# A change to a kernel

A Trainium2 kernel in Tile. Each change is traced through the code before it is run; then its result is given, and at the end why.

## The inputs

From the reference program:

~~~python
D_MODEL = 1024
BATCH = 1
SEQ = 256
DEPTH = 1
D_MIX = D_MODEL
ATT_HEADS = 8
HEAD_DIM = 64
D_ATT = ATT_HEADS * HEAD_DIM
D_CONV = D_MIX - D_ATT
DILATED_PATTERNS = ((128, 1), (512, 4), (2048, 16))
ROPE_THETA = 500000.0
ROT_DIM = HEAD_DIM // 4
CONV_WIDTH = 31
N_MEM = 256
XATT_HEADS = 4
XATT_HEAD_DIM = D_MODEL // XATT_HEADS
D_FF = 4 * D_MODEL
D_IN = 3 * D_ATT + 2 * D_CONV
EPS = 1e-6
NEG_INF = -1e30
DEPTH_2 = 2
D_MIX_2 = D_MODEL
DN_HEADS = 6
DN_WIDTH = DN_HEADS * HEAD_DIM
FX_HEADS = 6
FX_WIDTH = FX_HEADS * HEAD_DIM
POOL_GROUPS = 4
POOL_WIDTH = D_MIX_2 - DN_WIDTH - FX_WIDTH
POOL_GROUP_DIM = POOL_WIDTH // POOL_GROUPS
POOL_WINDOWS = (2, 4, 8, 16)
CONV_WIDTH_2 = 4
DN_CHUNK = 64
FX_BLOCK = 128
D_FF_2 = 2816
N_EXPERTS = 8
TOP_K = 2
D_FF_EXPERT = 1536
N_DENSE = (DEPTH_2 + 1) // 2
N_MOE = DEPTH_2 // 2
N_IN = 4 * DN_WIDTH + 2 * DN_HEADS + 3 * FX_WIDTH + FX_HEADS + POOL_WIDTH
F32 = jnp.float32
_drawn_inputs = setup_inputs
def setup_inputs(seed=0):
    out = dict(first_inputs(seed))
    for name, value in second_inputs(seed + 1).items():
        if name != "x":
            out[name + "_2"] = value
    return out
def setup_inputs(seed=0):
    import zlib
    import numpy as np
    out = dict(_drawn_inputs(seed))
    spreads = {}
    factors = {'norm_mix_g': 3.899,
     'conv_ln_g': 3.298,
     'conv_ln_b': 3.757,
     'norm_x_g': 8.0,
     'norm_mem_g': 8.0,
     'dn_onorm_2': 2.81,
     'fx_qnorm_2': 4.902,
     'fx_knorm_2': 7.517,
     'norm_mlp_g': 3.104}
    for name, (base, spread) in spreads.items():
        noise = np.random.default_rng([zlib.crc32(name.encode()), seed]).standard_normal(out[name].shape)
        drawn = base * np.exp(spread * noise) if base else spread * noise
        out[name] = __import__('jax').numpy.asarray(drawn.astype(out[name].dtype))
    for name, factor in factors.items():
        out[name] = (out[name] * factor).astype(out[name].dtype)
    return out
~~~

## The kernel

This version passes the check below. Parts that the changes do not touch are left out, as marked.

~~~python
import math
import numpy as np
import concourse.bass as bass
import concourse.tile as tile
from concourse import mybir
F32 = mybir.dt.float32
F32R = mybir.dt.float32r
I32 = mybir.dt.int32
AF = mybir.ActivationFunctionType
ALU = mybir.AluOpType
AX = mybir.AxisListType
PSUM = bass.MemoryType.PSUM
P = 128
T = 256
D = 1024
KD = D // P
NH1 = 8
HD = 64
NF1 = 32
XH = 4
NH2 = 6
NP2 = NH2 // 2
DF2 = 2816
NF2 = DF2 // P
NE = 8
DFE = 1536
NFE = DFE // P
CW = 31
EPS = 1e-6
BIG = 1e30
BLK = 8
def _sections():
    secs = []
    def stat(sec, name, idx, nts, nk, korder=None):
        secs.append((sec, [(name, idx, k, [(c * P, P)]) for c in nts for k in (korder or range(nk))]))
    def mov(sec, name, idx, c0, n, width, nk):
        secs.append((sec, [(name, idx, k, [(c0 + j * width, width)]) for j in range(n) for k in range(nk)]))
    ag = [c for i in range(4) for c in (12 + i, 16 + i)]
    stat("ag", "w_in", (0,), ag, KD)
    mov("v", "w_in", (0,), 1024, 1, 512, KD)
    stat("qk", "w_in", (0,), [c for i in range(4) for c in (i, 4 + i)], KD)
    stat("xk", "w_xk", (0,), range(8), KD)
    mov("xv", "w_xv", (0,), 0, 2, 512, KD)
    stat("wo", "w_out", (0,), range(8), KD)
    stat("xq", "w_xq", (0,), range(8), KD)
    stat("xo", "w_xo", (0,), range(8), KD)
    stat("up", "w_up", (0,), range(NF1), KD)
    stat("down", "w_down", (0,), range(8), NF1)
    for l in range(2):
        s = str(l)
        abf = [(1536, 6), (None, 26), (1542, 6), (None, 26), (2700, 6), (None, 58)]
        secs.append(("abf" + s, [("w_in_2", (l,), k, abf) for k in range(KD)]))
        off = {"dq": 0, "dk": 384, "dv": 768, "dz": 1152, "fq": 1548, "fk": 1932, "fv": 2316, "pl": 2706}
        for n, cnt in (("dk", 3), ("dq", 3), ("fq", 3), ("fk", 3), ("dv", 3), ("dz", 3)):
            secs.append((n + s, [("w_in_2", (l,), k, [(off[n] + c * P, P)]) for c in range(cnt) for k in range(KD)]))
        mov("fv" + s, "w_in_2", (l,), off["fv"], 1, 384, KD)
        secs.append(("pl" + s, [("w_in_2", (l,), k, [(off["pl"] + c * P, P)]) for c in range(2) for k in range(KD)]))
        stat("wo" + s, "w_out_2", (l,), range(8), KD)
        if l == 0:
            secs.append(("ffn", [(n, (0,), k, [(c * P, P)]) for c in range(NF2)
                                 for n in ("ffn_gate_2", "ffn_up_2") for k in range(KD)]))
            stat("fd", "ffn_down_2", (0,), range(8), NF2)
    for e in range(NE):
        secs.append((f"eg{e}", [(n, (0, e), k, [(c * 512, 512)]) for c in range(3)
                                for n in ("moe_gate_2", "moe_up_2") for k in range(KD)]))
        mov(f"ed{e}", "moe_down_2", (0, e), 0, 2, 512, NFE)
    return secs
def _plan():
    blocks, where, total = [], {}, 0
    cur, off = None, 0
    for sec, units in _sections():
# ... lines 72 to 74 left out
        for u in units:
# ... lines 76 to 79 left out
            cur.append(u)
            lst.append((len(blocks) - 1, off, w))
            off += w
        where[sec] = lst
# ... lines 84 to 91 left out
def _pack_weights(inp):
    blocks, _, info, total = _plan()
    flat = np.zeros(total, np.float32)
    for b, (o, wd) in zip(blocks, info):
        dst = flat[o:o + wd * P].reshape(P, wd)
        c = 0
        for name, idx, k, segs in b:
            src = inp[name][idx][k * P:(k + 1) * P]
            for c0, n in segs:
                if c0 is not None:
                    dst[:, c:c + n] = src[:, c0:c0 + n]
                c += n
    return flat
def _fm(v):
    return np.ascontiguousarray(v.reshape(-1, P).T)
def _bc(v):
    return np.broadcast_to(v.reshape(1, -1), (P, v.size))
def _param_cols():
    cols = [("mixg", 8), ("xg", 8), ("memg", 8), ("mlpg", 8), ("fing", 8),
            ("cb", 4), ("clg", 4), ("clb", 4), ("cw", 4 * CW)]
    for l in range(2):
        cols += [(f"n1{l}", 8), (f"n2{l}", 8), (f"dc{l}", 36), (f"on{l}", 1), (f"fq{l}", 1), (f"fk{l}", 1),
                 (f"ps{l}", 2), (f"pw{l}", 128), (f"dt{l}", 6), (f"al{l}", 6), (f"fb{l}", 6)]
    cols += [("rt", 64), ("n2b", D)]
    off, o = {}, 0
    for n, w in cols:
        off[n] = (o, w)
        o += w
    return off, o
# ... lines 121 to 123 left out
    def put(name, v):
        o, w = off[name]
        a[:, o:o + w] = v
# ... lines 127 to 151 left out
NBR = 18 + 768
def _const_cols():
    cols = [("qc", 256), ("qs", 256), ("kc", 256), ("ks", 256), ("lm", 512), ("id", 128), ("tri", 256), ("dm", 128),
            ("tu", 128), ("su", 128), ("io", 256), ("md", 128), ("mt", 128), ("eye", 256), ("rc", 512), ("lt", 64)]
    cols += [("br", 18 + 768)]
    off, o = {}, 0
    for n, w in cols:
        off[n] = (o, w)
        o += w
    return off, o
# ... lines 162 to 164 left out
    def put(name, v):
        o, w = off[name]
        a[:, o:o + w] = v
# ... lines 168 to 184 left out
    cnt = np.zeros((T, T))
# ... lines 186 to 200 left out
    one = np.zeros((P, 18))
# ... lines 202 to 216 left out
class _Stream:
    def __init__(self, nc, dram, raws, hi, lo, piece=1024):
        _, self.where, self.info, _ = _plan()
        self.nc, self.dram, self.raws, self.pools, self.piece = nc, dram, raws, (hi, lo), piece
        self.n, self.tiles, self.tag = 0, {}, ""
    def load(self, b):
# ... lines 223 to 226 left out
        raw = ring.tile([P, BLK * P], F32, tag="raw", name=f"raw{self.tag}{b}")
        hi = self.pools[0].tile([P, BLK * P], F32R, tag="whi", name=f"whi{self.tag}{b}")
        lo = self.pools[1].tile([P, BLK * P], F32R, tag="wlo", name=f"wlo{self.tag}{b}")
# ... lines 230 to 234 left out
        self.tiles[b] = (hi, lo)
    def take(self, sec):
        for b, o, w in self.where[sec]:
            if b not in self.tiles:
                self.load(b)
            hi, lo = self.tiles[b]
            yield hi[:, o:o + w], lo[:, o:o + w]
def emit(tc, xT, memT, wts, params, consts, out, tap=None):
# ... lines 243 to 245 left out
    def pool(name, bufs=1, space=None, st=None):
        kw = {} if space is None else {"space": space}
        return (st or es).enter_context(tc.tile_pool(name=name, bufs=bufs, **kw))
# ... lines 249 to 253 left out
    psD = pool("psD", 3, PSUM)
    psF = pool("psF", 2, PSUM)
    uid = [0]
    def nm(s):
        uid[0] += 1
        return f"{s}_{uid[0]}"
    def tl(p, shape, tag, dt=F32, bufs=None):
        kw = {} if bufs is None else {"bufs": bufs}
        return p.tile(shape, dt, tag=tag, name=nm(tag), **kw)
    def bank(which=None):
        return tl(which or psD, [P, 512], "bank")
    V, S, G, PE = nc.vector, nc.scalar, nc.gpsimd, nc.tensor
    def mm(o, l, r, start=True, stop=True, **kw):
        PE.matmul(o, l, r, start=start, stop=stop, **kw)
    sets = {"E": "exp_and_others", "L": "natural_log_exp_and_others", "S": "silu_and_others"}
# ... lines 269 to 271 left out
    def act_set(new):
        if acts["set"] == new:
            return
        pre = S.preload_act_table_set(sets[new]).ins
        for name in acts["used"]:
            tc.add_manual_dep(pre, name, order, reason="table set")
        acts.update(set=new, pre=pre, used=[])
    def actv(o, i, func, **kw):
        need = serves.get(func)
        if need and (acts["set"] or "-") not in need:
            act_set(need[-1])
        ins = S.activation(o, i, func, **kw).ins
        if need and not acts.get("off"):
            tc.add_manual_dep(ins, acts["pre"].name, order, reason="table set")
            acts["used"].append(ins.name)
    def tt(o, a, b, op, eng=None):
        (eng or V).tensor_tensor(out=o, in0=a, in1=b, op=op)
    def stt(o, a, s, b, op0, op1):
        V.scalar_tensor_tensor(out=o, in0=a, scalar=s, in1=b, op0=op0, op1=op1)
    def ttr(o, a, b, op0, op1, init, acc):
        V.tensor_tensor_reduce(out=o, in0=a, in1=b, op0=op0, op1=op1, scale=1.0, scalar=init, accum_out=acc)
# ... lines 293 to 295 left out
    pm = cp.tile([P, pn], F32, name="pm")
    cn -= NBR
    cs = cp.tile([P, cn - NC1], F32, name="cs")
    br = cp.tile([64, NBR], F32R, name="br")
    cs1 = [None]
    def pr(name, a=0, n=None):
        o, w = poff[name]
        return pm[:, o + a:o + (w if n is None else a + n)]
    def cst(name, a=0, n=None):
        o, w = coff[name]
        buf = cs1[0] if o < NC1 else cs
        o -= 0 if o < NC1 else NC1
        return buf[:, o + a:o + (w if n is None else a + n)]
    W = _Stream(nc, wts, [wraw], whi, wlo)
# ... lines 310 to 319 left out
    ones = cp.tile([P, P], F32, name="ones")
    G.memset(ones, 1.0)
    bones = cp.tile([P, P], F32, name="bones")
# ... lines 323 to 325 left out
    pz = [cp.tile([P, 4, P], F32, name=f"pz{c}") for c in range(3)]
    for t in pz:
        G.memset(t, 0.0)
    eps = cp.tile([P, 1], F32, name="eps")
    G.memset(eps, EPS)
    ln8 = cp.tile([P, 1], F32, name="ln8")
    G.memset(ln8, -math.log(8.0))
    ident = cst("id")
    def split(src, hi, lo):
        S.copy(hi, src)
        tt(lo, src, hi.bitcast(F32), ALU.subtract)
    def rsqrt_from(ps, scale, n, tag="rs", bias=None, bufs=3):
        w = tl(sm, [P, n], "lnt" if n == T else "lns")
        actv(w, ps, AF.Ln, bias=eps, scale=scale)
        r = tl(sm, [P, n], tag, bufs=bufs)
        actv(r, w, AF.Exp, bias=0.0 if bias is None else bias, scale=-0.5)
        return r
    def to_cols(r):
        ps = bank(psF)
        for t in range(2):
            PE.transpose(ps[:, t * P:(t + 1) * P], r[:, t * P:(t + 1) * P], ident)
        c = tl(sm, [P, 2], "rcol", bufs=2)
        V.tensor_copy(c, ps[:, 0:T:P])
        return c
    class Norm:
        def __init__(self, g, pe=False):
            self.g, self.pe = g, bank(psF) if pe else None
            self.hi, self.lo, self.acc = [None] * KD, [None] * KD, None
        def chunk(self, c, src, extra=None):
            if c % 2 == 0:
                self.two = [tl(act, [P, 2 * T], f"x{n}{c // 2}", F32R) for n in ("hi", "lo")]
# ... lines 357 to 367 left out
            else:
                a = tl(sm, [P, T], "sqa", bufs=2)
                tt(a, self.acc, sq, ALU.add)
                self.acc = a
        def finish(self, cols=False):
            ps = self.pe
            if ps is None:
                ps = bank(psF)
                mm(ps[:, :T], ones, self.acc)
            self.rstd = rsqrt_from(ps[:, :T], 1.0 / D, T, "rstd", bufs=2)
        def cols(self):
            self.rcol = to_cols(self.rstd)
        def col(self, t):
            return self.rcol[:, t:t + 1]
    def dense_s(sec, hi, lo, nk, evac, nts, hook=None, it=None):
        it = it or W.take(sec)
        for nt in nts:
            ps = bank(psA)[:, :T]
            for k in range(nk):
                wh, wl = next(it)
                mm(ps, wh, hi[k], k == 0, False)
                mm(ps, wh, lo[k], False, False)
                mm(ps, wl, hi[k], False, k == nk - 1)
            evac(nt, ps)
            if hook:
                hook()
        return it
    def dense_m(sec, hi, lo, nk, width, evac, n, hook=None):
        it = W.take(sec)
        for j in range(n):
            pss = [bank(psA), bank(psA)]
            for k in range(nk):
                wh, wl = next(it)
                for t in range(2):
                    ps, sl = pss[t][:, :width], slice(t * P, (t + 1) * P)
                    mm(ps, hi[k][:, sl], wh, k == 0, False)
                    mm(ps, lo[k][:, sl], wh, False, False)
                    mm(ps, hi[k][:, sl], wl, False, k == nk - 1)
            for t in range(2):
                evac(j, t, pss[t][:, :width])
            if hook:
                hook()
    def mids(p, n):
        return ([tl(p, [P, T], f"mhi{c}", F32R) for c in range(n)],
                [tl(p, [P, T], f"mlo{c}", F32R) for c in range(n)])
# ... lines 413 to 415 left out
    with ExitStack() as st:
        at = pool("b1", 1, st=st)
        cs1[0] = at.tile([P, NC1], F32, name="cs1")
# ... lines 419 to 427 left out
        def ev_ag(nt, ps):
            c = nt // 2
            if nt % 2 == 0:
                a = tl(at, [P, T], "ahalf", bufs=2)
                stt(a, ps, 0.5, n1.rstd, ALU.mult, ALU.mult)
                ahalf[c] = a
            else:
                g = tl(at, [P, T], "gate", bufs=2)
                tt(g, ps, n1.rstd, ALU.mult)
                th = tl(at, [P, T], "gth", bufs=2)
                actv(th, g, AF.Tanh, scale=0.5)
                stt(upad[c][:, 15:15 + T], th, 1.0, ahalf[c], ALU.add, ALU.mult)
# ... lines 440 to 442 left out
        brf = at.tile([64, NBR], F32, name="brf")
# ... lines 444 to 447 left out
        def conv_steps():
            for c in range(4):
                a = cacc[c]
                for i in range(CW):
                    wcol = pr("cw", c * CW + i, 1)
                    src = upad[c][:, i:i + T]
                    if i == 0:
                        S.activation(a, src, AF.Identity, bias=pr("cb", c, 1), scale=wcol)
                    else:
                        stt(a, src, wcol, a, ALU.mult, ALU.add)
                    yield
        conv = conv_steps()
        def conv_hook(n=5):
            for _ in range(n):
                if next(conv, "end") == "end":
                    return
        n1.cols()
        vtok = [tl(at, [P, 512], f"vtok{t}") for t in range(2)]
        def ev_v(j, t, ps):
            S.activation(vtok[t], ps, AF.Copy, scale=n1.col(t))
# ... lines 468 to 529 left out
        def ev_xk(nt, ps):
            tt(xk[nt], ps, nmem.rstd, ALU.mult)
        def ev_xv(j, t, ps):
            S.activation(xv[t][:, j * 512:(j + 1) * 512], ps, AF.Copy, scale=nmem.col(t))
# ... lines 534 to 536 left out
        ps = bank()
# ... lines 538 to 546 left out
        ps = bank()
# ... lines 548 to 561 left out
    def residual_dense(sec, hi, lo, nk, norm):
        def ev(nt, ps):
            tt(h[nt], ps, h[nt], ALU.add)
            if norm is not None:
                norm.chunk(nt, h[nt])
        dense_s(sec, hi, lo, nk, ev, range(8))
# ... lines 568 to 573 left out
    with ExitStack() as st:
        at = pool("b1x", 1, st=st)
        xq = [tl(at, [P, T], f"xq{c}") for c in range(8)]
        mhi, mlo = mids(at, 8)
        def ev_xq(nt, ps):
            tt(xq[nt], ps, nx.rstd, ALU.mult)
        itq = W.take("xq")
        for hd in range(XH):
# ... lines 582 to 602 left out
            po = bank()
            for dc in range(2):
                for kt_ in range(2):
                    mm(po[:, dc * T:(dc + 1) * T], xv[kt_][:, (2 * hd + dc) * P:(2 * hd + dc + 1) * P],
                       pt[:, kt_ * T:(kt_ + 1) * T], kt_ == 0, kt_ == 1)
            for dc in range(2):
                split(po[:, dc * T:(dc + 1) * T], mhi[2 * hd + dc], mlo[2 * hd + dc])
        nmlp = Norm(lambda c: pr("mlpg", c, 1))
        residual_dense("xo", mhi, mlo, KD, nmlp)
    st1.close()
# ... lines 613 to 615 left out
    gg = cp.tile([P, 8], F32, name="gg")
    tt(gg, pr("fing"), pr("n10"), ALU.mult)
    with ExitStack() as st:
        at = pool("b1m", 1, st=st)
        uhi = [tl(at, [P, T], f"uhi{c}", F32R) for c in range(NF1)]
        ulo = [tl(at, [P, T], f"ulo{c}", F32R) for c in range(NF1)]
        r2 = tl(at, [P, T], "r2")
        tt(r2, nmlp.rstd, nmlp.rstd, ALU.mult)
        def ev_up(nt, ps):
            r = tl(at, [P, T], "relu", bufs=2)
            S.activation(r, ps, AF.Relu)
            v = tl(at, [P, T], "relu2", bufs=2)
            tt(v, r, r, ALU.mult)
            split(v, uhi[nt], ulo[nt])
        dense_s("up", nmlp.hi, nmlp.lo, KD, ev_up, range(NF1))
        nfin = Norm(lambda c: gg[:, c:c + 1])
        facc = [None]
        def ev_down(nt, ps):
            t = h[nt]
            tmp = tl(sm, [P, T], "rs", bufs=3)
            tt(tmp, ps, r2, ALU.mult)
            tt(t, tmp, h[nt], ALU.add)
            nfin.chunk(nt, t)
            sq = tl(sm, [P, T], "sq", bufs=3)
            S.activation(sq, t, AF.Square, scale=pr("fing", nt, 1))
            if facc[0] is None:
                facc[0] = sq
            else:
                a = tl(sm, [P, T], "fsa", bufs=2)
                tt(a, facc[0], sq, ALU.add)
                facc[0] = a
        dense_s("down", uhi, ulo, NF1, ev_down, range(8))
    nfin.finish()
    ps = bank()
    mm(ps[:, :T], ones, facc[0])
    fr2 = tl(sm, [P, T], "fr2", bufs=1)
    tt(fr2, nfin.rstd, nfin.rstd, ALU.mult)
    tt(fr2, ps[:, :T], fr2, ALU.mult)
    rx = rsqrt_from(fr2, 1.0 / D, T)
    rfin = nfin.rstd
    rin = tl(sm, [P, T], "rin", bufs=1)
    tt(rin, rx, rfin, ALU.mult)
    for c in range(KD):
        stt(h[c], h[c], pr("fing", c, 1), rfin, ALU.mult, ALU.mult)
    if tap and tap("x1", h):
        return es.close()
    nrm = nfin
    nrm.rstd = rin
    nrm.cols()
    def mixer(l, norm2):
        s = str(l)
        hi, lo, rstd = nrm.hi, nrm.lo, nrm.rstd
        with ExitStack() as st:
            dn = pool("dn" + s, 1, st=st)
            dr = pool("dr" + s, 1, bass.MemoryType.DRAM, st=st)
            dd = dr.tile([12, P * 129], F32, name="dd" + s)
            dz = dr.tile([96, 256], F32, name="dz" + s)
            mhi, mlo = [None] * 8, [None] * 8
            def mid(c, th, tlo):
                mhi[c] = tl(dn, [P, T], th, F32R)
                mlo[c] = tl(dn, [P, T], tlo, F32R)
                return mhi[c], mlo[c]
            def t2(tag, shape=None, dt=F32, bufs=1):
                return tl(dn, shape or [P, T], tag, dt, bufs)
            abf = t2("cva", bufs=2)
            def ev_abf(nt, ps):
                tt(abf, ps, rstd, ALU.mult)
            dense_s("abf" + s, hi, lo, KD, ev_abf, (0,))
            ps = bank()
            for t in range(2):
                PE.transpose(ps[:, t * P:(t + 1) * P], abf[:, t * P:(t + 1) * P], ident)
            pt = ps[:, :T].rearrange("p (t f) -> p t f", t=2)
            def b3(ap, n=6):
                return ap.unsqueeze(1).to_broadcast([P, 2, n])
            xa = t2("ga0", [P, 2, 12])
            rt = t2("rt", [P, 2, 18])
            rhl = t2("rhl", [P, 2, 64])
            G.memset(rhl, 0.0)
            tt(xa[:, :, 0:6], pt[:, :, 0:6], b3(pr("dt" + s)), ALU.add)
            stt(xa[:, :, 6:12], pt[:, :, 64:70], -1.0, b3(pr("fb" + s)), ALU.mult, ALU.subtract)
            eb = t2("geb", [P, 2, 6])
            actv(eb, pt[:, :, 32:38], AF.Exp, scale=-1.0)
            V.tensor_scalar_add(eb, eb, 1.0)
            V.reciprocal(rt[:, :, 0:6], eb)
            ax = t2("ga1", [P, 2, 12])
            stt(ax, xa, -1.0, xa, ALU.mult, ALU.max)
            ex = t2("ga2", [P, 2, 12])
            actv(ex, ax, AF.Exp, scale=-1.0)
            u1 = t2("ga3", [P, 2, 12])
            V.tensor_scalar_add(u1, ex, 1.0)
            lg = t2("ga4", [P, 2, 12])
            actv(lg, u1, AF.Ln)
            nd = t2("ga5", [P, 2, 12])
            stt(nd, u1, -1.0, ex, ALU.add, ALU.subtract)
            V.reciprocal(u1, u1)
            tt(nd, nd, u1, ALU.mult)
            tt(lg, lg, nd, ALU.subtract)
            stt(lg, xa, 0.0, lg, ALU.max, ALU.add)
            ea = t2("gea", [P, 6])
            actv(ea, pr("al" + s), AF.Exp)
            gl = t2("gl", [P, 2, 12])
            stt(gl[:, :, 0:6], lg[:, :, 0:6], -1.0, b3(ea), ALU.mult, ALU.mult)
            V.tensor_scalar_mul(gl[:, :, 6:12], lg[:, :, 6:12], -1.0)
            ps = bank()
            mm(ps[:, 0:12], cst("tu"), gl[:, 0, :])
            mm(ps[:, 12:24], cst("tu"), gl[:, 1, :], True, False)
            mm(ps[:, 18:24], ones, gl[:, 0, 6:12], False, True)
            mm(ps[:, 24:30], ones, gl[:, 0, 0:6])
            V.tensor_copy(rt[:, :, 6:18], ps[:, 0:24].rearrange("p (t f) -> p t f", t=2))
            kdf = t2("kdf", [P, 6])
            tt(kdf, ps[:, 24:30], rt[:, 0, 6:12], ALU.subtract)
            actv(kdf, kdf, AF.Exp)
            rhi = rhl[:, :, 0:18]
            S.copy(rhi.bitcast(F32R), rt)
            tt(rhl[:, :, 32:50].bitcast(F32R), rt, rhi, ALU.subtract)
            ps = bank()
            for t in range(2):
                PE.transpose(ps[:64, t * P:(t + 1) * P], rhl[:, t, :], ident)
            rows = t2("rows", [64, T], F32R)
            V.tensor_copy(rows, ps[:64, :T])
            def spread(o, i):
                mm(o, br[:, i:i + 1].to_broadcast([64, P]), rows)
            cwh = t2("cwh", [P, 36])
            V.tensor_scalar_mul(cwh, pr("dc" + s), 0.5)
            ypads = [t2(f"ypad{i}", [P, T + 3]) for i in range(2)]
            for y in ypads:
                G.memset(y[:, 0:3], 0.0)
            ncv = [0]
            def conv_silu(ci, ps, dst):
                y = ypads[ncv[0] % 2]
                ncv[0] += 1
                tt(y[:, 3:], ps, rstd, ALU.mult)
                a = t2("cva", bufs=2)
                S.activation(a, y[:, 0:T], AF.Copy, scale=cwh[:, 4 * ci:4 * ci + 1])
                for i in range(1, 4):
                    stt(a, y[:, i:i + T], cwh[:, 4 * ci + i:4 * ci + i + 1], a, ALU.mult, ALU.add)
                th = t2("cvt", bufs=2)
                actv(th, a, AF.Tanh)
                stt(dst, th, 1.0, a, ALU.add, ALU.mult)
            def rn_of(src, scale, psp, tag, bias=None):
                sq = t2(tag, bufs=2)
                S.activation(sq, src, AF.Square)
                ps = bank(psp)
                mm(ps[:, :T], bones, sq)
                return rsqrt_from(ps[:, :T], scale, T, "rs", bias)
            kT = [t2(f"kT{c}") for c in range(3)]
            kbq = [t2(f"kbq{c}", [P, 2, 2, P]) for c in range(3)]
            vT = [t2(f"vT{c}") for c in range(3)]
            v3 = lambda a: a.rearrange("p (n t) -> p n t", n=2)
            act_set("E")
            dense_s("dk" + s, hi, lo, KD, lambda nt, ps: conv_silu(3 + nt, ps, kT[nt]), range(3))
            dense_s("dq" + s, hi, lo, KD, lambda nt, ps: conv_silu(nt, ps, vT[nt]), range(3))
            act_set("L")
            for c in range(3):
                rn = rn_of(kT[c], 1.0, psD, "l2s")
                tt(kT[c], kT[c], rn, ALU.mult)
                ps = bank()
                mm(ps[:, :T], br[:, 18 + c * P:18 + (c + 1) * P], rows)
                tt(kbq[c][:, :, 0, :], v3(kT[c]), v3(ps[:, :T]), ALU.mult)
                rn = rn_of(vT[c], 1.0, psD, "l2s")
                stt(kbq[c][:, :, 1, :], v3(vT[c]), 0.125, v3(rn), ALU.mult, ALU.mult)
            b4 = lambda a, n=4: a.unsqueeze(1).to_broadcast([P, n, P])
            g4 = lambda a: a.rearrange("p (n i) -> p n i", n=4)
            fl = lambda a: a.rearrange("p n i -> p (n i)")
            qk = [t2(f"qk{hd}", [P, 2, P]) for hd in range(6)]
            Xs, Xts, As = [], [], []
            sub = t2("pws", [96, 16, 16], bufs=2)
            for c in range(3):
                psg = bank()
                for j in range(2):
                    hd = 2 * c + j
                    spread(psg[:, j * T:(j + 1) * T], 6 + hd)
                dec = t2("w4", [P, 2, 2, P], bufs=4)
                for j in range(2):
                    for n in range(2):
                        stt(dec[:, j, n, :], psg[:, j * T + n * P:j * T + (n + 1) * P], rt[:, n, 6 + 2 * c + j:7 + 2 * c + j],
                            cst("dm"), ALU.subtract, ALU.add)
                actv(dec, dec, AF.Exp)
                At = t2("w4", [P, 4, P], bufs=4)
                for j in range(2):
                    hd, hs = 2 * c + j, slice(64 * j, 64 * j + 64)
                    ps = bank()
                    for n in range(2):
                        mm(ps[:, n * T:(n + 1) * T], kT[c][hs, n * P:(n + 1) * P], kbq[c][hs, n, :, :])
                    p4 = ps.rearrange("p (n a i) -> p n a i", n=2, a=2)
                    tt(At[:, 2 * j:2 * j + 2], p4[:, :, 0, :], dec[:, j], ALU.mult)
                    tt(qk[hd], p4[:, :, 1, :], dec[:, j], ALU.mult)
                ps = bank()
                for i in range(4):
                    PE.transpose(ps[:, i * P:(i + 1) * P], At[:, i, :], ident)
                A = t2(f"A{c}", [P, 4, P])
                S.copy(A, g4(ps))
                nc.scalar.dma_start(out=bass.AP(dd.tensor, dd.offset + 4 * c * P * 129, [[P, P], [P * 129, 4], [1, P]]), in_=At)
                nc.scalar.dma_start(out=sub[32 * c:32 * c + 32],
                                    in_=bass.AP(dd.tensor, dd.offset + 4 * c * P * 129, [[16 * 129, 32], [P, 16], [1, 16]]))
                As.append(A)
            z = t2("cva", [96, 16, 16], bufs=2)
            V.tensor_copy(z, cst("eye")[:96].rearrange("p (c r) -> p c r", c=16))
            w = t2("pws", [96, 16, 16], bufs=2)
            for r in range(1, 16):
                stt(w[:, :r, :r], z[:, :r, :r], -1.0, sub[:, :r, r].unsqueeze(1).to_broadcast([96, r, r]), ALU.mult, ALU.mult)
                V.tensor_reduce(out=z[:, :r, r:r + 1], in_=w[:, :r, :r], axis=AX.X, op=ALU.add)
            nc.scalar.dma_start(out=dz, in_=z.rearrange("p c r -> p (c r)"))
            zc = t2("cvt", [P, 12, 16], bufs=2)
            nc.scalar.dma_start(out=zc, in_=bass.AP(dz.tensor, dz.offset, [[16, P], [2048, 12], [1, 16]]))
            for c in range(3):
                X = t2(f"X{c}", [P, 4, P])
                Xt = t2(f"Xt{c}", [P, 4, P])
                tt(Xt.rearrange("p n (b r) -> p n b r", b=8), zc[:, 4 * c:4 * c + 4].unsqueeze(2).to_broadcast([P, 4, 8, 16]),
                   cst("md").rearrange("p (b r) -> p b r", b=8).unsqueeze(1).to_broadcast([P, 4, 8, 16]), ALU.mult)
                V.transpose(out=fl(X), in_=fl(Xt))
                Xs.append(X)
                Xts.append(Xt)
            for c in range(3):
                A, X, Xt = As[c], Xs[c], Xts[c]
                ps = bank()
                for i in range(4):
                    mm(ps[:, i * P:(i + 1) * P], A[:, i, :], Xt[:, i, :])
                pp = t2("w4", [P, 4, P], bufs=4)
                tt(pp, g4(ps), b4(cst("mt")), ALU.mult)
                ps = bank()
                for i in range(4):
                    mm(ps[:, i * P:(i + 1) * P], X[:, i, :], pp[:, i, :])
                tt(Xt, Xt, g4(ps), ALU.subtract)
                V.transpose(out=fl(X), in_=fl(Xt))
            lo2 = ((slice(0, 32), slice(32, 64)), (slice(64, 96), slice(96, 128)))
            for c in range(3):
                A, X, Xt = As[c], Xs[c], Xts[c]
# ... lines 844 to 846 left out
                for r, q in lo2:
                    S.copy(pz[c][r, :, q], g4(ps)[r, :, q])
                ps = bank()
                for i in range(4):
# ... lines 851 to 854 left out
                for r, q in lo2:
                    S.activation(Xt[r, :, q], g4(ps)[r, :, q], AF.Copy, scale=-1.0)
                S.activation(X[32:64, :, 0:32], g4(ps2)[32:64, :, 0:32], AF.Copy, scale=-1.0)
            for c in range(3):
                A, X, Xt = As[c], Xs[c], Xts[c]
# ... lines 860 to 865 left out
                for i in range(4):
                    mm(ps[:64, i * HD:(i + 1) * HD], X[:64, i, :64], p64[:64, i, :])
                S.activation(Xt[:64, :, 64:], ps[:64, :T].rearrange("p (n i) -> p n i", n=4), AF.Copy, scale=-1.0)
            qn = [t2(f"fqn{c}") for c in range(3)]
            kn = [t2(f"fkn{c}") for c in range(3)]
            def ev_f(dst, g, bias):
                def ev(nt, ps):
                    tt(dst[nt], ps, rstd, ALU.mult)
                    rn = rn_of(dst[nt], 1.0 / HD, psF, "l2s", bias)
                    stt(dst[nt], dst[nt], pr(g + s), rn, ALU.mult, ALU.mult)
                return ev
            dense_s("fq" + s, hi, lo, KD, ev_f(qn, "fq", ln8), range(3))
            dense_s("fk" + s, hi, lo, KD, ev_f(kn, "fk", None), range(3))
            fv = [t2(f"fv{t}", [P, 384]) for t in range(2)]
            def ev_fv(j, t, ps):
                S.activation(fv[t], ps, AF.Copy, scale=nrm.col(t))
            dense_m("fv" + s, hi, lo, KD, 384, ev_fv, 1)
            for c in range(3):
                psc = bank(psF)
                for j in range(2):
                    spread(psc[:, j * T:(j + 1) * T], 12 + 2 * c + j)
                cms = []
                for j in range(2):
                    hd = 2 * c + j
                    cm = t2("cm", [P, 384], bufs=2)
                    stt(cm[:, 0:P], psc[:, j * T:j * T + P], rt[:, 0, 12 + hd:13 + hd], cst("tri", P, P), ALU.subtract, ALU.add)
                    stt(cm[:, P:], psc[:, j * T:(j + 1) * T], rt[:, 1, 12 + hd:13 + hd], cst("tri"), ALU.subtract, ALU.add)
                    cms.append(cm)
                pts = []
                for j in range(2):
                    hd, hs = 2 * c + j, slice(64 * j, 64 * j + 64)
                    ps = bank(psF)
                    mm(ps[:, 0:P], qn[c][hs, 0:P], kn[c][hs, 0:P])
                    mm(ps[:, P:P + T], qn[c][hs, P:T], kn[c][hs, :])
                    cm = cms[j]
                    p = t2("fp", [P, 384], bufs=2)
                    mx = t2("fmx", [P, 4], bufs=4)
                    segs = (slice(0, P), slice(P, P + T))
                    for q in range(2):
                        ttr(p[:, segs[q]], ps[:, segs[q]], cm[:, segs[q]], ALU.subtract, ALU.max, -BIG, mx[:, q:q + 1])
                    V.tensor_scalar_mul(mx[:, 0:2], mx[:, 0:2], -1.0)
                    for q in range(2):
                        actv(p[:, segs[q]], p[:, segs[q]], AF.Exp, bias=mx[:, q:q + 1], accum_out=mx[:, 2 + q:3 + q])
                    V.reciprocal(mx[:, 2:4], mx[:, 2:4])
                    for q in range(2):
                        V.tensor_scalar_mul(p[:, segs[q]], p[:, segs[q]], mx[:, 2 + q:3 + q])
                    pt_ps = bank(psF)
                    for i in range(3):
                        PE.transpose(pt_ps[:, i * P:(i + 1) * P], p[:, i * P:(i + 1) * P], ident)
                    pt_ = t2("fpt", [P, 384], bufs=2)
                    S.copy(pt_, pt_ps[:, :384])
                    pts.append(pt_)
                po = bank(psF)
                for j in range(2):
                    hs = slice(64 * j, 64 * j + 64)
                    vs = slice(c * P + 64 * j, c * P + 64 * j + 64)
                    mm(po[hs, 0:T], fv[0][:, vs], pts[j][:, 0:T], True, False)
                    mm(po[hs, P:T], fv[1][:, vs], pts[j][:, T:384], False, True)
                split(po[:, :T], *mid(3 + c, f"fqn{c}", f"fkn{c}"))
            act_set("E")
            vT = [t2(f"vT{c}") for c in range(3)]
            dense_s("dv" + s, hi, lo, KD, lambda nt, ps: conv_silu(6 + nt, ps, vT[nt]), range(3))
            zs = [t2(f"z{c}") for c in range(3)]
            def ev_z(nt, ps):
                z = zs[nt]
                stt(z, ps, 0.5, rstd, ALU.mult, ALU.mult)
                th = t2("cvt", bufs=2)
                actv(th, z, AF.Tanh)
                stt(z, th, 1.0, z, ALU.add, ALU.mult)
            dense_s("dz" + s, hi, lo, KD, ev_z, range(3))
            vb = [t2(f"vb{n}", [P, 6, HD]) for n in range(2)]
            b64 = lambda a: a.unsqueeze(2).to_broadcast([P, 6, HD])
            h6 = lambda a: a[:, :384].rearrange("p (h d) -> p h d", h=6)
            for n in range(2):
                ps = bank()
                for c in range(3):
                    PE.transpose(ps[:, c * P:(c + 1) * P], vT[c][:, n * P:(n + 1) * P], ident)
                tt(vb[n], h6(ps), b64(rt[:, n, 0:6]), ALU.mult)
            ps = bank()
            for c in range(3):
                PE.transpose(ps[:, c * P:(c + 1) * P], kT[c][:, 0:P], ident)
            kd = t2("kd", [P, 6, HD])
            tt(kd, h6(ps), b64(kdf), ALU.mult)
# ... lines 949 to 951 left out
            eg = t2("eg", [P, 3, P])
            actv(eg, ps[:, :384].rearrange("p (c i) -> p c i", c=3), AF.Exp)
            kbe = t2("X1", [P, 3, P])
            qd = t2("X2", [P, 3, P])
            for c in range(3):
                tt(kbe[:, c, :], kbq[c][:, 1, 0, :], eg[:, c, :], ALU.mult)
                tt(qd[:, c, :], kbq[c][:, 1, 1, :], eg[:, c, :], ALU.mult)
            ps = bank()
            for hd in range(6):
                mm(ps[:, hd * HD:(hd + 1) * HD], Xts[hd // 2][:, 2 * (hd % 2), :], vb[0][:, hd, :])
            vn0 = t2("A0", [P, 6, HD])
            S.copy(vn0, h6(ps))
            ps = bank()
            for hd in range(6):
                mm(ps[64 * (hd % 2):64 * (hd % 2) + 64, (hd // 2) * HD:(hd // 2 + 1) * HD], kd[:, hd, :], vn0[:, hd, :])
            st_ = t2("st", [P, 3, HD])
            S.copy(st_, ps[:, :192].rearrange("p (c d) -> p c d", c=3))
            r1 = t2("A2", [P, 6, HD])
            for j in range(2):
                ps = bank()
                hs = slice(64 * j, 64 * j + 64)
                for c in range(3):
                    mm(ps[:, c * HD:(c + 1) * HD], kbe[hs, c, :], st_[hs, c, :])
                tt(r1[:, j::2, :], vb[1][:, j::2, :], ps[:, :192].rearrange("p (c d) -> p c d", c=3), ALU.subtract)
            ps = bank()
            for hd in range(6):
                mm(ps[:, hd * HD:(hd + 1) * HD], Xts[hd // 2][:, 2 * (hd % 2) + 1, :], r1[:, hd, :])
            vn1 = t2("A1", [P, 6, HD])
            S.copy(vn1, h6(ps))
            ot = [t2(f"vT{c}") for c in range(3)]
            for c in range(3):
                ps = bank()
                for j in range(2):
                    hd, hs = 2 * c + j, slice(64 * j, 64 * j + 64)
                    mm(ps[hs, :P], vn0[:, hd, :], qk[hd][:, 0, :])
                    mm(ps[hs, P:T], vn1[:, hd, :], qk[hd][:, 1, :], True, False)
                    mm(ps[hs, P:T], st_[hs, c, :], qd[hs, c, :], False, True)
                S.copy(ot[c], ps[:, :T])
            def ev_pl(nt, ps):
                x = t2("px", [P, T + 16], bufs=2)
                G.memset(x[:, 0:16], 0.0)
                tt(x[:, 16:], ps, rstd, ALU.mult)
                ws = t2("pws", bufs=2)
                a = x
                for lvl in range(4):
                    d = 1 << lvl
                    b = t2(f"pa{lvl % 2}", [P, T + 16])
                    G.memset(b[:, 0:16], 0.0)
                    tt(b[:, 16:], a[:, 16:], a[:, 16 - d:16 - d + T], ALU.add)
                    a = b
                    if lvl // 2 == nt:
                        g = slice(64 * (lvl % 2), 64 * (lvl % 2) + 64)
                        tt(ws[g], a[g, 16:], cst("rc", nt * T, T)[g], ALU.mult)
                    if lvl == 2 * nt + 1:
                        break
                tt(ws, ws, x[:, 16:], ALU.subtract)
                ps = bank(psF)
                for j in range(2):
                    hs = slice(64 * j, 64 * j + 64)
                    mm(ps[hs, :T], pr("pw" + s, nt * HD, HD)[hs], ws[hs])
                y = t2("pws", bufs=2)
                V.tensor_scalar_mul(y, ps[:, :T], pr("ps" + s, nt, 1))
                split(y, *mid(6 + nt, f"mh{nt}", f"ml{nt}"))
            dense_s("pl" + s, hi, lo, KD, ev_pl, range(2))
            act_set("L")
            for c in range(3):
                rn = rn_of(ot[c], 1.0 / HD, psD, "l2s")
                stt(ot[c], ot[c], pr("on" + s), rn, ALU.mult, ALU.mult)
                tt(ot[c], ot[c], zs[c], ALU.mult)
                split(ot[c], *mid(c, f"kT{c}", f"kbq{c}"))
            if l:
                norm2.n2b = [t2("w4", [P, 512], bufs=4) for _ in range(2)]
                for i in range(2):
                    nc.sync.dma_start(out=norm2.n2b[i], in_=params[:, pn + 512 * i:pn + 512 * (i + 1)])
            residual_dense("wo" + s, mhi, mlo, KD, norm2)
    nrm2 = Norm(lambda c: pr("n20", c, 1))
    mixer(0, nrm2)
    nrm = nrm2
# ... lines 1030 to 1032 left out
    with ExitStack() as st:
        at = pool("ff", 1, st=st)
# ... lines 1035 to 1037 left out
        def ev_gu(nt, ps):
            c = nt // 2
            if nt % 2 == 0:
                g = tl(at, [P, T], "fg", bufs=2)
                tt(g, ps, nrm.rstd, ALU.mult)
                actv(g, g, AF.Silu)
                tt(g, g, nrm.rstd, ALU.mult, G)
                gs[c] = g
            else:
                u = tl(at, [P, T], "fu", bufs=2)
                tt(u, ps, gs[c], ALU.mult)
                split(u, uhi[c], ulo[c])
        dense_s("ffn", nrm.hi, nrm.lo, KD, ev_gu, range(2 * NF2))
        nn = Norm(lambda c: pr("n11", c, 1))
        residual_dense("fd", uhi, ulo, NF2, nn)
    act_set("L")
    nn.finish()
    nn.cols()
# ... lines 1056 to 1058 left out
    class Route:
        def __init__(self):
            self.lg, self.acc = None, None
        def chunk(self, c, src):
            if self.lg is None:
                self.lg = bank(psF)
            x = tl(sm, [P, T], "rs", bufs=3)
            S.activation(x, src, AF.Copy, scale=pr("n21", c, 1))
            mm(self.lg[:NE, :T], pr("rt", c * NE, NE), x, c == 0, c == KD - 1)
            sq = tl(sm, [P, T], "sq", bufs=3)
            S.activation(sq, src, AF.Square)
            if self.acc is None:
                self.acc = sq
            else:
                a = tl(sm, [P, T], "sqa", bufs=2)
                tt(a, self.acc, sq, ALU.add)
                self.acc = a
            if c % 4 == 3:
# ... lines 1077 to 1090 left out
    mo = pool("mo")
    def t3(tag, shape, dt=F32, bufs=1):
        return tl(mo, shape, tag, dt, bufs)
    cr = [t3("onr", [P, P], F32R), t3("sur", [P, P], F32R)]
    G.tensor_copy(cr[0], ones)
    G.tensor_copy(cr[1], cst("su"))
    xnh, xnl = ([[t3(f"xn{n}{2 * t + c}", [P, 2 * T], F32R) for c in range(2)] for t in range(2)] for n in "hl")
    lgs = t3("lgs", [NE, T])
    V.tensor_copy(lgs, route.lg[:NE, :T])
    ps = bank(psF)
# ... lines 1101 to 1115 left out
    V.tensor_reduce(out=rank, in_=cmpa, axis=AX.X, op=ALU.add)
    selr = t3("sel", [P, 2, NE], F32R)
    V.tensor_single_scalar(selr, rank, 1.5, op=ALU.is_lt)
    sel = selr.bitcast(F32)
    ps = bank(psF)
# ... lines 1121 to 1128 left out
    V.tensor_reduce(out=cmax, in_=ps[:, 2 * NE:3 * NE], axis=AX.X, op=ALU.max)
# ... lines 1130 to 1140 left out
    V.tensor_reduce(out=rm[:, 0:2], in_=lgt, axis=AX.X, op=ALU.max)
# ... lines 1142 to 1144 left out
    V.tensor_reduce(out=rm[:, 2:4], in_=lgt, axis=AX.X, op=ALU.add)
# ... lines 1146 to 1149 left out
    V.tensor_reduce(out=rm[:, 0:2], in_=gate, axis=AX.X, op=ALU.add)
    V.reciprocal(rm[:, 0:2], rm[:, 0:2])
    tt(gate, gate, bc8(rm[:, 0:2]), ALU.mult)
    mo2 = pool("mo2")
    def t3(tag, shape, dt=F32, bufs=1):
        return tl(mo2, shape, tag, dt, bufs)
    W.raws = [wraw, pool("mraw", 3)]
    def experts(s0, tg):
        W.tiles, W.tag = {}, tg
# ... lines 1159 to 1228 left out
def _arrays(inputs):
    inp = {k: np.asarray(v) for k, v in inputs.items()}
    fmx = lambda a: np.ascontiguousarray(a[0].T.reshape(KD, P, T).transpose(1, 0, 2).reshape(P, KD * T))
    return {"in_x_dram": fmx(inp["x"]), "in_mem_dram": fmx(inp["mem"]), "in_w_dram": _pack_weights(inp),
            "in_p_dram": _pack_params(inp), "in_c_dram": _consts()}
def kernel(**inputs):
    import concourse.bacc as bacc
    from concourse.bass_utils import run_bass_kernel_spmd
    arrays = _arrays(inputs)
    nc = bacc.Bacc("TRN2", target_bir_lowering=False, num_devices=1)
    args = [nc.dram_tensor(n, a.shape, mybir.dt.from_np(a.dtype), kind="ExternalInput").ap() for n, a in arrays.items()]
    o = nc.dram_tensor("out_0_dram", (T, D), F32, kind="ExternalOutput").ap()
    with tile.TileContext(nc) as tc:
        emit(tc, *args, o)
    r = run_bass_kernel_spmd(nc, [arrays], core_ids=[0])
    return r.results[0]["out_0_dram"].reshape(1, T, D)
~~~

## The check

Each version is built for the chip and then run in the instruction-level simulator with its race detector on. The run must end, and the outputs must be finite and agree with the reference within bounds. A version can fail by a data race, a semaphore race, a deadlock, NaN or inf, wrong values, a read of memory that it has not written, or a refusal by the build. The simulator fills memory that was never written with NaN and refuses most reads of bytes that still belong to an earlier tile. Tile gives a tile its slot at its first write; tiles of one tag take their slots in the order in which the code first writes them, while other ready work may be reordered; a deadlock over slots is found when the kernel is built.

## Change 1, to the kernel above

~~~diff
--- before.py
+++ after.py
@@ -51,7 +51,7 @@
         abf = [(1536, 6), (None, 26), (1542, 6), (None, 26), (2700, 6), (None, 58)]
         secs.append(("abf" + s, [("w_in_2", (l,), k, abf) for k in range(KD)]))
         off = {"dq": 0, "dk": 384, "dv": 768, "dz": 1152, "fq": 1548, "fk": 1932, "fv": 2316, "pl": 2706}
-        for n, cnt in (("dk", 3), ("dq", 3), ("fq", 3), ("fk", 3), ("dv", 3), ("dz", 3)):
+        for n, cnt in (("dk", 3), ("fq", 3), ("fk", 3), ("dq", 3), ("dv", 3), ("dz", 3)):
             secs.append((n + s, [("w_in_2", (l,), k, [(off[n] + c * P, P)]) for c in range(cnt) for k in range(KD)]))
         mov("fv" + s, "w_in_2", (l,), off["fv"], 1, 384, KD)
         secs.append(("pl" + s, [("w_in_2", (l,), k, [(off["pl"] + c * P, P)]) for c in range(2) for k in range(KD)]))
@@ -681,6 +681,35 @@
             def ev_abf(nt, ps):
                 tt(abf, ps, rstd, ALU.mult)
             dense_s("abf" + s, hi, lo, KD, ev_abf, (0,))
+            cwh = t2("cwh", [P, 36])
+            V.tensor_scalar_mul(cwh, pr("dc" + s), 0.5)
+            ypads = [t2(f"ypad{i}", [P, T + 3]) for i in range(2)]
+            for y in ypads:
+                G.memset(y[:, 0:3], 0.0)
+            ncv = [0]
+            def conv_silu(ci, ps, dst):
+                y = ypads[ncv[0] % 2]
+                ncv[0] += 1
+                tt(y[:, 3:], ps, rstd, ALU.mult)
+                a = t2("cva", bufs=2)
+                S.activation(a, y[:, 0:T], AF.Copy, scale=cwh[:, 4 * ci:4 * ci + 1])
+                for i in range(1, 4):
+                    stt(a, y[:, i:i + T], cwh[:, 4 * ci + i:4 * ci + i + 1], a, ALU.mult, ALU.add)
+                th = t2("cvt", bufs=2)
+                actv(th, a, AF.Tanh)
+                stt(dst, v3(th), 1.0, v3(a), ALU.add, ALU.mult)
+            v3 = lambda a: a.rearrange("p (n t) -> p n t", n=2)
+            def rn_of(src, scale, psp, tag, bias=None):
+                sq = t2(tag, bufs=2)
+                S.activation(sq if len(src.shape) == 2 else v3(sq), src, AF.Square)
+                ps = bank(psp)
+                mm(ps[:, :T], bones, sq)
+                return rsqrt_from(ps[:, :T], scale, T, "rs", bias)
+            kT = [t2(f"kT{c}") for c in range(3)]
+            kbq = [t2(f"kbq{c}", [P, 2, 2, P]) for c in range(3)]
+            act_set("E")
+            dense_s("dk" + s, hi, lo, KD, lambda nt, ps: conv_silu(3 + nt, ps, v3(kT[nt])), range(3))
+            act_set("L")
             ps = bank()
             for t in range(2):
                 PE.transpose(ps[:, t * P:(t + 1) * P], abf[:, t * P:(t + 1) * P], ident)
@@ -735,71 +764,37 @@
             V.tensor_copy(rows, ps[:64, :T])
             def spread(o, i):
                 mm(o, br[:, i:i + 1].to_broadcast([64, P]), rows)
-            cwh = t2("cwh", [P, 36])
-            V.tensor_scalar_mul(cwh, pr("dc" + s), 0.5)
-            ypads = [t2(f"ypad{i}", [P, T + 3]) for i in range(2)]
-            for y in ypads:
-                G.memset(y[:, 0:3], 0.0)
-            ncv = [0]
-            def conv_silu(ci, ps, dst):
-                y = ypads[ncv[0] % 2]
-                ncv[0] += 1
-                tt(y[:, 3:], ps, rstd, ALU.mult)
-                a = t2("cva", bufs=2)
-                S.activation(a, y[:, 0:T], AF.Copy, scale=cwh[:, 4 * ci:4 * ci + 1])
-                for i in range(1, 4):
-                    stt(a, y[:, i:i + T], cwh[:, 4 * ci + i:4 * ci + i + 1], a, ALU.mult, ALU.add)
-                th = t2("cvt", bufs=2)
-                actv(th, a, AF.Tanh)
-                stt(dst, th, 1.0, a, ALU.add, ALU.mult)
-            def rn_of(src, scale, psp, tag, bias=None):
-                sq = t2(tag, bufs=2)
-                S.activation(sq, src, AF.Square)
-                ps = bank(psp)
-                mm(ps[:, :T], bones, sq)
-                return rsqrt_from(ps[:, :T], scale, T, "rs", bias)
-            kT = [t2(f"kT{c}") for c in range(3)]
-            kbq = [t2(f"kbq{c}", [P, 2, 2, P]) for c in range(3)]
-            vT = [t2(f"vT{c}") for c in range(3)]
-            v3 = lambda a: a.rearrange("p (n t) -> p n t", n=2)
-            act_set("E")
-            dense_s("dk" + s, hi, lo, KD, lambda nt, ps: conv_silu(3 + nt, ps, kT[nt]), range(3))
-            dense_s("dq" + s, hi, lo, KD, lambda nt, ps: conv_silu(nt, ps, vT[nt]), range(3))
-            act_set("L")
             for c in range(3):
                 rn = rn_of(kT[c], 1.0, psD, "l2s")
                 tt(kT[c], kT[c], rn, ALU.mult)
                 ps = bank()
                 mm(ps[:, :T], br[:, 18 + c * P:18 + (c + 1) * P], rows)
                 tt(kbq[c][:, :, 0, :], v3(kT[c]), v3(ps[:, :T]), ALU.mult)
-                rn = rn_of(vT[c], 1.0, psD, "l2s")
-                stt(kbq[c][:, :, 1, :], v3(vT[c]), 0.125, v3(rn), ALU.mult, ALU.mult)
             b4 = lambda a, n=4: a.unsqueeze(1).to_broadcast([P, n, P])
             g4 = lambda a: a.rearrange("p (n i) -> p n i", n=4)
             fl = lambda a: a.rearrange("p n i -> p (n i)")
-            qk = [t2(f"qk{hd}", [P, 2, P]) for hd in range(6)]
+            qk = [t2(f"qk{c}", [P, 4, P]) for c in range(3)]
             Xs, Xts, As = [], [], []
             sub = t2("pws", [96, 16, 16], bufs=2)
+            def products(dst, c, a, dec):
+                for j in range(2):
+                    hs = slice(64 * j, 64 * j + 64)
+                    ps = bank()
+                    for n in range(2):
+                        mm(ps[:, n * P:(n + 1) * P], kT[c][hs, n * P:(n + 1) * P], kbq[c][hs, n, a, :])
+                    tt(dst[:, 2 * j:2 * j + 2], v3(ps[:, :T]), dec[:, 2 * j:2 * j + 2], ALU.mult)
             for c in range(3):
                 psg = bank()
                 for j in range(2):
-                    hd = 2 * c + j
-                    spread(psg[:, j * T:(j + 1) * T], 6 + hd)
-                dec = t2("w4", [P, 2, 2, P], bufs=4)
+                    spread(psg[:, j * T:(j + 1) * T], 6 + 2 * c + j)
+                dec = qk[c]
                 for j in range(2):
                     for n in range(2):
-                        stt(dec[:, j, n, :], psg[:, j * T + n * P:j * T + (n + 1) * P], rt[:, n, 6 + 2 * c + j:7 + 2 * c + j],
-                            cst("dm"), ALU.subtract, ALU.add)
+                        stt(dec[:, 2 * j + n, :], psg[:, j * T + n * P:j * T + (n + 1) * P],
+                            rt[:, n, 6 + 2 * c + j:7 + 2 * c + j], cst("dm"), ALU.subtract, ALU.add)
                 actv(dec, dec, AF.Exp)
                 At = t2("w4", [P, 4, P], bufs=4)
-                for j in range(2):
-                    hd, hs = 2 * c + j, slice(64 * j, 64 * j + 64)
-                    ps = bank()
-                    for n in range(2):
-                        mm(ps[:, n * T:(n + 1) * T], kT[c][hs, n * P:(n + 1) * P], kbq[c][hs, n, :, :])
-                    p4 = ps.rearrange("p (n a i) -> p n a i", n=2, a=2)
-                    tt(At[:, 2 * j:2 * j + 2], p4[:, :, 0, :], dec[:, j], ALU.mult)
-                    tt(qk[hd], p4[:, :, 1, :], dec[:, j], ALU.mult)
+                products(At, c, 0, dec)
                 ps = bank()
                 for i in range(4):
                     PE.transpose(ps[:, i * P:(i + 1) * P], At[:, i, :], ident)
@@ -876,10 +871,28 @@
                 return ev
             dense_s("fq" + s, hi, lo, KD, ev_f(qn, "fq", ln8), range(3))
             dense_s("fk" + s, hi, lo, KD, ev_f(kn, "fk", None), range(3))
+            act_set("E")
+            dense_s("dq" + s, hi, lo, KD, lambda nt, ps: conv_silu(nt, ps, kbq[nt][:, :, 1, :]), range(3))
+            vT = [t2(f"vT{c}") for c in range(3)]
+            dense_s("dv" + s, hi, lo, KD, lambda nt, ps: conv_silu(6 + nt, ps, v3(vT[nt])), range(3))
+            zs = [t2(f"z{c}") for c in range(3)]
+            def ev_z(nt, ps):
+                z = zs[nt]
+                stt(z, ps, 0.5, rstd, ALU.mult, ALU.mult)
+                th = t2("cvt", bufs=2)
+                actv(th, z, AF.Tanh)
+                stt(z, th, 1.0, z, ALU.add, ALU.mult)
+            dense_s("dz" + s, hi, lo, KD, ev_z, range(3))
             fv = [t2(f"fv{t}", [P, 384]) for t in range(2)]
             def ev_fv(j, t, ps):
                 S.activation(fv[t], ps, AF.Copy, scale=nrm.col(t))
             dense_m("fv" + s, hi, lo, KD, 384, ev_fv, 1)
+            act_set("L")
+            for c in range(3):
+                q = kbq[c][:, :, 1, :]
+                rn = rn_of(q, 1.0, psD, "l2s")
+                stt(q, q, 0.125, v3(rn), ALU.mult, ALU.mult)
+                products(qk[c], c, 1, qk[c])
             for c in range(3):
                 psc = bank(psF)
                 for j in range(2):
@@ -922,17 +935,6 @@
                     mm(po[hs, 0:T], fv[0][:, vs], pts[j][:, 0:T], True, False)
                     mm(po[hs, P:T], fv[1][:, vs], pts[j][:, T:384], False, True)
                 split(po[:, :T], *mid(3 + c, f"fqn{c}", f"fkn{c}"))
-            act_set("E")
-            vT = [t2(f"vT{c}") for c in range(3)]
-            dense_s("dv" + s, hi, lo, KD, lambda nt, ps: conv_silu(6 + nt, ps, vT[nt]), range(3))
-            zs = [t2(f"z{c}") for c in range(3)]
-            def ev_z(nt, ps):
-                z = zs[nt]
-                stt(z, ps, 0.5, rstd, ALU.mult, ALU.mult)
-                th = t2("cvt", bufs=2)
-                actv(th, z, AF.Tanh)
-                stt(z, th, 1.0, z, ALU.add, ALU.mult)
-            dense_s("dz" + s, hi, lo, KD, ev_z, range(3))
             vb = [t2(f"vb{n}", [P, 6, HD]) for n in range(2)]
             b64 = lambda a: a.unsqueeze(2).to_broadcast([P, 6, HD])
             h6 = lambda a: a[:, :384].rearrange("p (h d) -> p h d", h=6)
@@ -983,8 +985,8 @@
                 ps = bank()
                 for j in range(2):
                     hd, hs = 2 * c + j, slice(64 * j, 64 * j + 64)
-                    mm(ps[hs, :P], vn0[:, hd, :], qk[hd][:, 0, :])
-                    mm(ps[hs, P:T], vn1[:, hd, :], qk[hd][:, 1, :], True, False)
+                    mm(ps[hs, :P], vn0[:, hd, :], qk[c][:, 2 * j, :])
+                    mm(ps[hs, P:T], vn1[:, hd, :], qk[c][:, 2 * j + 1, :], True, False)
                     mm(ps[hs, P:T], st_[hs, c, :], qd[hs, c, :], False, True)
                 S.copy(ot[c], ps[:, :T])
             def ev_pl(nt, ps):
@@ -1013,7 +1015,6 @@
                 V.tensor_scalar_mul(y, ps[:, :T], pr("ps" + s, nt, 1))
                 split(y, *mid(6 + nt, f"mh{nt}", f"ml{nt}"))
             dense_s("pl" + s, hi, lo, KD, ev_pl, range(2))
-            act_set("L")
             for c in range(3):
                 rn = rn_of(ot[c], 1.0 / HD, psD, "l2s")
                 stt(ot[c], ot[c], pr("on" + s), rn, ALU.mult, ALU.mult)
~~~

### Trace

1. Hunks in order.
- `_sections`: the per-layer order becomes dk, fq, fk, dq, dv, dz. Widths and counts are unchanged.
- After `dense_s("abf"...)`: `cwh`, `ypads`, `conv_silu`, `v3`, `rn_of`, `kT` and `kbq` move up. The dk projection runs under set E, then `act_set("L")`, all before the transposes of `abf`. Tags cva, cvt, cwh, ypad, kT, kbq and psA banks are touched.
- The old block goes. The q projection and q norm leave this place. `qk` becomes three `[P, 4, P]` tiles, `products` is new, and `dec = qk[c]` replaces a w4 tile.
- After fk: dq into `kbq[nt][:, :, 1, :]`, then dv, dz and fv; then set L, the q norms, and `products(qk[c], c, 1, qk[c])`.
- The old dv/dz block goes, the output matmuls index `qk[c][:, 2 * j]` and `2 * j + 1`, and the last `act_set("L")` goes.

2. Weight order. Packing and reading both go through `_plan`, reading by its `where`, so a moved section is found by its own entries. One unit list of dk is 3 * 8 = 24 units of 128 columns. The new emission order abf, dk, fq, fk, dq, dv, dz, fv, pl equals the section order, whereas formerly fv was taken before dv. A fv block that pl might share now has no dv or dz loads between its two uses. The block cutting and the body of `load` are partly left out. Nothing printed makes the ring demand larger.

3. Can the cva tag deadlock? It has two slots. `abf` takes one, and `a` of dk trip 0 takes the other. Trip 1's `a` needs one of the two again: the slot of `abf`, whose last readers are `PE.transpose(ps[...], abf[...], ident)`, now written after all three dk trips, or that of trip 0's `a`. What do these transposes need?
- They need `abf` written, `ident`, and a bank of psD.
- The dk trips draw only psA banks, so the transposes write the next psD tile in tag order, and the earlier psD tiles end with readers that do not depend on dk.
- `ident` is taken before `cs1[0]` exists, so it lies in `cs`.
- They are PE instructions with no manual dependence on a table load.

The transposes are ready work that may go ahead of blocked Scalar work. Trip 1 then gets the slot of `abf` or that of trip 0's `a`, freed by trip 0's last `stt`, and trip 2 whichever is free. The dk matmuls do not wait for cva except through psA banks, and a psA bank is read by `tt(y[:, 3:], ps, rstd, ...)`, which needs only a ypad. Trip 2 reuses ypad 0, whose readers are trip 0's copy and three stt, already able to run. There is no circle.

4. Does a table-set edge close a circle around it? The load for L waits on the three dk Tanh, which wait on cva slots. `actv(eb, pt[...], AF.Exp...)` waits on the L load. Nothing in dk waits on `eb`, since the transposed bank is in psD. The load for E after fk waits on the gate Exp and Ln, the Ln and Exp of the three k norms, the three dec Exp and the fq/fk Ln and Exp. Each depends only on earlier code and on slots freed by earlier code. The last L load waits on nine Tanh (dq, dv, dz), again with no later reader ahead of them.

5. Later cva and cvt users. cva order is abf, a, a, a, z, then six `a`. `z` ends with the DMA to `dz` and the loop of r up to 15. cvt is th three times, `zc`, then nine th. `zc` ends with the three `Xt` builds, all written before dq. Every slot is released by earlier code.

6. Shapes in `conv_silu`. `v3(th)`, `v3(a)` and `v3(kT[nt])` are `[P, 2, P]`, and `kbq[nt][:, :, 1, :]` is `[P, 2, P]` with steps 2P and 1. Element (n, t) maps to time n * 128 + t in both. `v3` is bound before the first call, though after the def. Operands lie in SBUF from partition 0, so the two-input quadrant hazard in the Trainium skill's VectorE page does not arise.

7. `rn_of`: for `q` the shape has three entries, so the output is `v3(sq)`, and `mm(ps[:, :T], bones, sq)` reads all 256 written columns. Tiles must have `.shape`; `dd.tensor` and `dd.offset` already show a tile acting as an access pattern. `stt(q, q, 0.125, v3(rn), ...)` is elementwise in place at identical addresses. Its value equals the old one.

8. `dec` layout. For c = 0, j = 0, n = 0 and 1 fill `dec[:, 0]` and `dec[:, 1]`; j = 1 fills 2 and 3. The same holds at c = 2 with heads 4 and 5. Exp covers all four. `products` multiplies `dst[:, 2j:2j+2]` by the same pair, so At index 2 * j + n is as formerly. With a = 0 it reads `kbq[c][hs, n, 0, :]`, written just above from `kT` and beta. The unwritten half a = 1 is not read there.

9. PSUM in `products`: two matmuls write columns 0:128 and 128:256 of one bank, both with start. By the Trainium skill's PSUM page, the second start clears bits, not data, and neither group accumulates further, so both results stand. `tt` takes one PSUM input and one SBUF input, which is legal. Different j use different banks of three.

10. Second call: `products(qk[c], c, 1, qk[c])`. q was written by dq and normalised just before; `kT[c]` still holds the normalised keys, as nothing writes it until the final `mid`. The in-place multiply reads decay pairs that At already used; Tile orders that read before the write. Result (2j + n) is q·k times decay, the old `qk[hd][:, n]`. Final readers use `2 * j` with vn0 and `2 * j + 1` with vn1, which agrees for every head.

11. Does anything overwrite decay, q or vT early? Tag qk has one slot per c and no other printed user. `vT` is now only v, then `ot`, whose write waits for the v transposes. `kbe` and `qd` read kbq of n = 1 after the normalisation. `kbq` is retagged only in the last `mid`. The fv and z tiles have their own tags.

12. Space: six tiles of 1024 bytes per partition become three of 2048 bytes, 6144 both ways. w4 still has four slots of 2048 bytes; no tag is added, so the pool does not grow.

13. Removed `act_set("L")`: between the new one and the output norms come only Exp and Ln through `actv`, plus Copy and Square outside it. Attention ran formerly with L too, so Exp is served there. The mixer leaves with set L, as it did.

14. Weighing. No fault was followed to an end. The riskiest new access is the late read of `abf` behind three cva allocations. It closes on the transposes needing only a psD bank and on the slot of trip 0's `a`, freed by trip 0's last `stt`. A hidden rule in `load` could turn it into a build-time deadlock. The expectation is that the version passes.

Verdict before the run: it passes the check (chance of passing: 84 in 100).

### Result

The version passed the check.

## Why change 1 passed

A near version failed with a data race:

~~~text
PsumBankConflict: PSUM bank conflict (core 0): PE WRITE(bank_632_5427) and the earlier PE WRITE(bank_632_5427) both use PSUM bank 3, partitions 0-31, and nothing orders them: the earlier instruction is PE instruction #3246 and engine PE is only synchronized with PE instructions through #3235. PSUM collision: two Tensor Engine matmuls from different row tiles (stationary operands at SBUF partitions 0 and 64, tiling mode 64x128) write the same PSUM bank quadrant (partitions 0-127 and 0-127) without ordering. The PE array runs different row tiles of one tiling mode concurrently; on trn2 this is NRT error 1004 (PSUM_COLLISION) at 4 or more fp32 columns per matmul and silently wrong sums at 1-2 c [cut]
~~~

From that version to this one:

~~~diff
--- before.py
+++ after.py
@@ -777,12 +777,11 @@
             Xs, Xts, As = [], [], []
             sub = t2("pws", [96, 16, 16], bufs=2)
-            def products(c, a):
-                ps = bank()
+            def products(dst, c, a, dec):
                 for j in range(2):
                     hs = slice(64 * j, 64 * j + 64)
+                    ps = bank()
                     for n in range(2):
-                        i = 2 * j + n
-                        mm(ps[:, i * P:(i + 1) * P], kT[c][hs, n * P:(n + 1) * P], kbq[c][hs, n, a, :])
-                return g4(ps)
+                        mm(ps[:, n * P:(n + 1) * P], kT[c][hs, n * P:(n + 1) * P], kbq[c][hs, n, a, :])
+                    tt(dst[:, 2 * j:2 * j + 2], v3(ps[:, :T]), dec[:, 2 * j:2 * j + 2], ALU.mult)
             for c in range(3):
                 psg = bank()
@@ -796,5 +795,5 @@
                 actv(dec, dec, AF.Exp)
                 At = t2("w4", [P, 4, P], bufs=4)
-                tt(At, products(c, 0), dec, ALU.mult)
+                products(At, c, 0, dec)
                 ps = bank()
                 for i in range(4):
@@ -894,5 +893,5 @@
                 rn = rn_of(q, 1.0, psD, "l2s")
                 stt(q, q, 0.125, v3(rn), ALU.mult, ALU.mult)
-                tt(qk[c], products(c, 1), qk[c], ALU.mult)
+                products(qk[c], c, 1, qk[c])
             for c in range(3):
                 psc = bank(psF)
~~~

The place where this could most easily have broken is the split of each product over heads. `products` multiplies `kT[c][hs, ...]` by `kbq[c][hs, n, a, :]`, with `hs` at partitions 0-63 for j = 0 and 64-127 for j = 1. The stationary operands therefore sit in two row tiles, while every output spans 128 partitions.

The Trainium skill's PSUM page says two TensorE writes from different row tiles of one tiling mode into one bank and quadrant raise a collision. Its Tensor engine page says such matmuls run concurrently. Queue order and disjoint columns do not help.

In the passing version `ps = bank()` stands inside the j loop, and `tt(dst[:, 2 * j:2 * j + 2], ...)` empties each bank. The two row tiles thus write different banks, and the two n matmuls sharing a bank use the same row tile. The kernel before the change also took its bank inside the j loop.

The near version called `bank()` once before the loop and wrote columns `i * P` with i = 2 * j + n, so i = 1 and i = 2 met in one bank from partitions 0 and 64. Its message names stationary operands at partitions 0 and 64, mode 64x128, one `bank_632_5427`. Likely this pair; the message does not say which `products` call.

On a chip. No chip run of this version is shown, and a pass in the simulator leaves that open.

The trace in hindsight. The forecast was right. The deciding place was only brushed: step 9 recorded "Different j use different banks of three" as a fact, but justified the shared bank by start bits and never asked about row tiles at partitions 0 and 64. Step 14 ranked the late read of `abf` as the riskiest access instead; the pass settles that the build finds no slot deadlock there and that the second `products` call gives the right values. Step 2 rested partly on the left-out bodies of `_plan` and `load`, and step 3 on the scheduler's freedom to move the transposes ahead.

To carry over. When matmuls over half-height operands (partitions 0-63 and 64-127) are regrouped, check that the two row tiles never write the same PSUM bank and quadrant without an ordering, even at disjoint columns; a bank taken per row tile keeps them apart.
